# A change to a kernel

A Trainium2 kernel in raw Bass. Each change is traced through the code before it is run; then its result is given, and at the end why.

## The inputs

From the reference program:

~~~python
D_MODEL = 1024
BATCH = 1
SEQ = 256
DEPTH = 1
RW_HEAD_DIM = 64
RW_WIDTH = D_MODEL // 2
RW_HEADS = RW_WIDTH // RW_HEAD_DIM
RW_DECAY_RANK = 64
RW_ICLR_RANK = 64
RW_GATE_RANK = 128
RW_GN_EPS = 64e-5
RET_QK_DIM = 64
RET_QK_WIDTH = D_MODEL // 2
RET_HEADS = RET_QK_WIDTH // RET_QK_DIM
RET_V_DIM = 2 * RET_QK_DIM
RET_V_WIDTH = RET_HEADS * RET_V_DIM
RET_CHUNK = 128
ROPE_BASE = 10000.0
RET_GN_EPS = 1e-5
D_FF = 2816
CONV_WIDTH = 3
RMS_EPS = 1e-6
RW_SIZES = (RW_WIDTH, RW_WIDTH, RW_WIDTH, RW_DECAY_RANK, RW_ICLR_RANK, RW_GATE_RANK)
RET_SIZES = (RET_QK_WIDTH, RET_QK_WIDTH, RET_V_WIDTH, RET_V_WIDTH)
RW_COLS = sum(RW_SIZES)
RET_COLS = sum(RET_SIZES)
IN_SIZES = (RW_COLS, RET_COLS, D_MODEL, D_MODEL)
IN_COLS = sum(IN_SIZES)
DEPTH_2 = 2
N_A_LAYERS = DEPTH_2 // 2
N_B_LAYERS = DEPTH_2 - N_A_LAYERS
SSM_EXPAND = 2
D_INNER = SSM_EXPAND * D_MODEL
SSM_HEAD_DIM = 64
SSM_HEADS = D_INNER // SSM_HEAD_DIM
SSM_GROUPS = 4
SSM_HPG = SSM_HEADS // SSM_GROUPS
def setup_inputs(seed=0):
    out = dict(first_inputs(seed))
    for name, value in second_inputs(seed + 1).items():
        if name != "x":
            out[name + "_2"] = value
    return out
def setup_inputs(seed=0):
    import zlib
    import numpy as np
    out = dict(_drawn_inputs(seed))
    spreads = {}
    factors = {'rw_w2': 8.0,
     'rw_lnx_b': 8.0,
     'ffn_conv_b': 6.115,
     'ssm_conv_b_2': 3.968,
     'kv_norm_w_2': 8.0,
     'k_norm_w_2': 8.0,
     'attn_norm_w_2': 8.0,
     'q_norm_w_2': 8.0,
     'attn_sinks_2': 34.393,
     'ple_norm_w_2': 8.0}
    for name, (base, spread) in spreads.items():
        noise = np.random.default_rng([zlib.crc32(name.encode()), seed]).standard_normal(out[name].shape)
        drawn = base * np.exp(spread * noise) if base else spread * noise
        out[name] = jnp.asarray(drawn.astype(out[name].dtype))
    for name, factor in factors.items():
        out[name] = (out[name] * factor).astype(out[name].dtype)
    return out
~~~

## The kernel

This version passes the check below. Parts that the changes do not touch are left out, as marked.

~~~python
from contextlib import ExitStack
import numpy as np
import concourse.bass as bass
from concourse import mybir
F32 = mybir.dt.float32
F32R = mybir.dt.float32r
I32 = mybir.dt.int32
ALU = mybir.AluOpType
ACT = mybir.ActivationFunctionType
AX = mybir.AxisListType
P = 128
D = 1024
# ... lines 13 to 16 left out
def constants():
# ... lines 18 to 35 left out
    where, at = {}, 0
    for n, a in parts.items():
        where[n] = (at, a.shape[1])
        at += a.shape[1]
    return where, np.concatenate([np.asarray(a, np.float32) for a in parts.values()], axis=1)
# ... lines 41 to 111 left out
def build(nc, io, out, where, ncols):
    ctx = ExitStack()
    with ctx:
# ... lines 115 to 117 left out
        def sem(name):
            if name not in sems:
                sems[name] = ctx.enter_context(nc.semaphore(name))
            return sems[name]
        consts = sb("consts", [P, ncols])
# ... lines 123 to 129 left out
        masks = nc.alloc_sbuf_tensor_at("masks", [P, 4, P], F32R, offset=lora_at)
# ... lines 131 to 140 left out
        def const(name):
            a, n = where[name]
            return consts[:, a:a + n]
        ident = const("ident")
# ... lines 145 to 154 left out
        def sm(at, *shape):
            n = int(np.prod(shape))
            v = small[:, at:at + n]
            if len(shape) == 2:
                v = v.rearrange("p (a b) -> p a b", a=shape[0])
            if len(shape) == 3:
                v = v.rearrange("p (a b c) -> p a b c", a=shape[0], b=shape[1])
            return v
# ... lines 163 to 198 left out
        cbm = postw[:, :].rearrange("p (a b) -> p a b", a=2)
# ... lines 200 to 203 left out
        wT = ar(22528, 2, 8, P)
        eT2 = ar(24576, 2, 512)
# ... lines 206 to 222 left out
        aoT = two(9216, 11264, KT, T)
        ssq, rstd = sm(0, 4), sm(4, 4)
        mean, var, rs8 = sm(8, 2, 32), sm(72, 2, 32), sm(136, 2, 32)
        dtv, adt, acs = sm(200, 2, 32), sm(264, 2, 32), sm(328, 2, 32)
# ... lines 227 to 233 stand in the diff
        fcol = sm(1292, 4)
        halfsq = sm(72, 2)
        rowsw = [ar(6672, D), ar(15360, D)]
        dump = ar(16400, D)
        om = sm(1296, 4)
        den, dsk = sm(1308, 12, 4), sm(1160, 12, 4)
        eps6 = sm(1364, 1)
        keep = sm(1308, 14)
        kwide = ar(21008, 2, 512)
        knorm = sm(72, 2, 8)
        kroot = sm(136, 2, 8)
        mx = sm(1366, 4, 4)
        nsinks = sm(1384, 16)
# ... lines 247 to 294 left out
        def full(eng, key):
            bank, n = use_of[key]
            eng.wait_ge(psum_full[bank], n)
            return PS[bank]
        def empty(ins, key):
            ins.then_inc(psum_emptied[use_of[key][0]], 1)
# ... lines 301 to 320 left out
        STEPS = [(g, n, hf) for g in range(4) for n in range(2) for hf in range(2)]
# ... lines 322 to 327 left out
        def _(pe):
            mm = pe.matmul
# ... lines 330 to 340 left out
            def mm3(out, a, b, start, stop):
                mm(out, a[0], b[0], start=start, stop=False)
                mm(out, a[0], b[1], start=False, stop=False)
                return mm(out, a[1], b[0], start=False, stop=stop)
# ... lines 345 to 521 left out
            for n in range(2):
# ... lines 523 to 540 left out
                for k in range(1, LEVELS):
# ... lines 542 to 551 left out
                    for q in range(2):
                        emptied(pe, ("t1", n, k, q))
                        for key, a, b, bank in ((("x", n, k, q), invT, t1, 2 * q), (("xt", n, k, q), t1, invT, 2 * q + 1)):
# ... lines 555 to 557 left out
                            for e in range(4):
                                hd = 4 * q + e
                                last = mm(ps[:, P * e:P * e + P], a[:, hd, :], b[:, hd, :], start=True, stop=True)
# ... lines 561 to 572 left out
                for p in range(4):
                    if n:
                        mm(ps[:, P * p:P * p + P], zr[:, p, n, 0:P], s0[:, p, :], start=True, stop=False)
                    for o in range(2):
                        hd = 2 * p + o
                        last = mm(ps[:, 64 * hd:64 * hd + 64], mats[:, hd, 2, :], vrow[:, n, 64 * hd:64 * hd + 64],
# ... lines 579 to 583 left out
                for hd in range(8):
                    last = mm(ps[:, 64 * hd:64 * hd + 64], invT[:, hd, :], rhs[:, 64 * hd:64 * hd + 64],
# ... lines 586 to 590 left out
                for p in range(4):
                    if n:
                        mm(ps[:, P * p:P * p + P], zr[:, p, n, P:2 * P], s0[:, p, :], start=True, stop=False)
                    for o in range(2):
                        hd = 2 * p + o
                        c = slice(64 * hd, 64 * hd + 64)
                        mm(ps[:, c], mats[:, hd, 3, :], vrow[:, n, c], start=(n == 0), stop=False)
                        last = mm(ps[:, c], mats[:, hd, 1, :], sa[:, c], start=False, stop=(n == 0 or o == 1))
                fill(last, ("y", n))
                if n == 0:
                    emptied(pe, ("kbT", 0), ("kbT", 1))
                    ps = take(pe, ("st",), 5)
                    for p in range(4):
                        c = slice(P * p, P * p + P)
                        mm(ps[:, c], krow[:, c], vrow[:, 0, c], start=True, stop=False)
                        last = mm(ps[:, c], brow[:, c], sa[:, c], start=False, stop=True)
                    fill(last, ("st",))
                dense(("y", n))
            def scores_of(n):
                for o in range(2):
                    r = slice(64 * o, 64 * o + 64)
                    ps = take(pe, ("s", n, o), 2 + o)
                    for p in range(4):
                        last = mm(ps[:, P * p:P * p + P], kTr[r, p, P * n:P * n + P], qT[r, p, P * n:P * n + P],
                                  start=True, stop=True)
                    fill(last, ("s", n, o))
            def outputs_of(n):
# ... lines 618 to 620 left out
                for g in range(2):
                    ps = take(pe, ("o", n, g), 4 + g)
                    for e in range(2):
                        p = 2 * g + e
                        if n:
                            mm(ps[:, 256 * e:256 * e + 256], qT[:, p, P:2 * P], rst[:, p, :], start=True, stop=False)
                        for o in range(2):
                            hd = 2 * p + o
                            last = mm(ps[:, 256 * e + P * o:256 * e + P * o + P], sT[:, hd, :],
# ... lines 630 to 632 left out
            for g in range(2):
                ps = take(pe, ("R", g), g)
                for e in range(2):
                    p = 2 * g + e
                    last = mm(ps[:, 256 * e:256 * e + 256], kr[:, 0, P * p:P * p + P], vr[:, 0, 256 * p:256 * p + 256],
# ... lines 638 to 709 left out
            for j in range(12):
# ... lines 711 to 724 left out
                if j == 9:
                    pe.wait_ge(sem("adt_ready"), 1)
                    ps = take(pe, ("ac",), 4)
                    for n in range(2):
                        mm(ps[:, 32 * n:32 * n + 32], const("incl"), adt[:, n, :], start=True, stop=True)
                    fill(mm(ps[:, 64:96], const("ones"), adt[:, 0, :], start=True, stop=True), ("ac",))
            def states(g):
                ps = take(pe, ("sst", g), 4 + g % 2)
# ... lines 733 to 745 stand in the diff
                ps = take(pe, ("yd", g, n), 6 + n)
                for e in range(8):
                    hd = 8 * g + e
                    last = mm(ps[:, 64 * e:64 * e + 64], wT[:, n, e, :], xd[:, n, 64 * hd:64 * hd + 64],
                              start=True, stop=True)
                fill(last, ("yd", g, n))
            def carried(g):
                emptied(pe, ("sst", g))
                ps = take(pe, ("yo", g), 6)
                fill(mm(ps[:, :], xbc[:, 20 + g, P:2 * P], ss0[:, g, :], start=True, stop=True), ("yo", g))
# ... lines 756 to 782 left out
            for n in range(2):
                ps = take(pe, ("cb", n), 6 + n)
                for g in range(4):
                    last = mm(ps[:, P * g:P * g + P], xbc[:, 16 + g, P * n:P * n + P], xbc[:, 20 + g, P * n:P * n + P],
                              start=True, stop=True)
                fill(last, ("cb", n))
            emptied(pe, ("bR",))
            pe.wait_ge(sem("xd_ready"), 2)
            states(0)
            states(1)
# ... lines 793 to 799 stand in the diff
            pe.wait_ge(sem("xd_ready"), 3)
            GATES = [(j, half, i) for j in (2, 3) for half in range(2) for i in range(2)][1:]
            for z, (g, n, hf) in enumerate(STEPS):
                if z % 4 == 2 and g:
                    group_turns(g - 1, 0)
# ... lines 805 to 812 left out
                if hf:
# ... lines 814 to 889 left out
                turns(("aoT", i, q), bank, [ao[:, i, P * (4 * q + j):P * (4 * q + j) + P] for j in range(4)])
            def scores(z):
                n, u, o, gh = UNITS[z]
                r = slice(64 * o, 64 * o + 64)
# ... lines 894 to 899 stand in the diff
                for e in range(nh):
                    last = mm(ps[:, w * e:w * e + w], aqT[r, u, nh * gh * n + e, P * n:P * n + P], akT[r, u, 0:w],
                              start=False, stop=(e == nh - 1))
                fill(last, ("as", z))
# ... lines 904 to 906 left out
            def values(z):
# ... lines 908 to 911 left out
                for e in range(nh):
                    for s in range(kt_):
                        last = mm(ps[:, 65 * e:65 * e + 65], aeT[:, z % 2, P * (kt_ * e + s):P * (kt_ * e + s) + P],
# ... lines 915 to 982 left out
        def _(sp):
# ... lines 984 to 988 left out
            for n, (name, w, r0, nk, c0, width) in enumerate(units):
                if n == LOADS:
                    sp.dma_start(consts[:, P:ncols], io["table"][:, P:ncols]).then_inc(sem("consts_landed"), 16)
# ... lines 992 to 1010 left out
        def _(pool):
# ... lines 1012 to 1033 left out
            for n in range(2):
                for k in range(1, LEVELS):
                    if k == 1:
                        pool.wait_ge(sem("mats_ready"), 8 * (n + 1))
                    for q in range(2):
# ... lines 1039 to 1042 left out
                        pool.tensor_tensor(lk[:, 4 * q:4 * q + 4, :], mats[:, 4 * q:4 * q + 4, 0, :],
                                           const(f"off{k}").unsqueeze(1).broadcast_to([P, 4, P]), ALU.mult) \
# ... lines 1045 to 1059 left out
            for g in range(4):
                for i in range(2):
                    part_of = xs[:, i, 512 * g:512 * g + 512].rearrange("p (a b) -> p a b", a=8)
                    pool.tensor_tensor(part_of, part_of, dsk_[:, 8 * g:8 * g + 8].unsqueeze(2).broadcast_to([P, 8, 64]),
# ... lines 1064 to 1069 left out
        def _(act):
            chain = [0]
            def link(ins):
                chain[0] += 1
                ins.then_inc(sem("act_chain"), 1)
                act.wait_ge(sem("act_chain"), chain[0])
            A = act.activation
            split_at = [1]
            def first_upper(half):
# ... lines 1079 to 1083 left out
                A(part(upper, PARTS, 0)[:, c], part(loaded, LOADS, 0)[:, c], ACT.Copy).then_inc(uppers, 1)
            def split_to(name, more=0):
                while split_at[0] <= min(index[name] + more + PARTS - 2, len(units) - 1):
# ... lines 1087 to 1089 left out
                    A(part(upper, PARTS, n), part(loaded, LOADS, n), ACT.Copy).then_inc(uppers, 1)
# ... lines 1091 to 1115 left out
            def row_sums(n, i):
# ... lines 1117 to 1124 left out
                A(rstd[:, i:i + 1], ssq[:, i:i + 1], ACT.Sqrt, scale=1.0 / D, bias=eps6).then_inc(sem("root"), 1)
            def first_sums(i):
# ... lines 1127 to 1129 left out
                A(halfsq[:, i:i + 1], ssq[:, 2 + i:3 + i], ACT.Identity, scale=1.0 / D, bias=eps6).then_inc(sem("sq_half"), 1)
            def other_sums(i):
# ... lines 1132 to 1135 left out
                A(rstd[:, i:i + 1], ssq[:, i:i + 1], ACT.Sqrt, scale=1.0 / D, bias=halfsq[:, i:i + 1]).then_inc(sem("root"), 1)
# ... lines 1137 to 1142 left out
            def post_first(key, n, i):
# ... lines 1144 to 1147 left out
                A(halfsq[:, i:i + 1], ssq[:, z:z + 1], ACT.Identity, scale=1.0 / D, bias=eps6).then_inc(sem("post_half"), 1)
# ... lines 1149 to 1164 left out
            def copy(dst, key, w=512, func=ACT.Copy, part_=P):
                ps = full(act, key)
                empty(A(dst, ps[0:part_, 0:w], func), key)
# ... lines 1168 to 1188 left out
            def dense_out(name, i):
                if name in ("rq", "rk"):
                    copy((qr if name == "rq" else kr)[:, i, :], (name, i))
                elif name[1] == "v":
                    f = int(name[2])
                    copy(vr[:, i, 512 * f:512 * f + 512], (name, i))
                elif name[1] == "g":
                    f = int(name[2])
                    copy(gr[:, i, 512 * f:512 * f + 512], (name, i), func=ACT.Silu)
                else:
                    f = int(name[2])
                    copy(sg[:, i, f // 2, 512 * (f % 2):512 * (f % 2) + 512], (name, i), func=ACT.Sigmoid)
            act.wait_ge(sem("keep_ready"), 1)
            for m, j in enumerate(RW):
                for c in (2 * j, 2 * j + 1):
                    ps = full(act, ("rw", c))
                    A(pr[:, c, 1:257], ps[:, 0:T], ACT.Identity, scale=keep[:, c:c + 1]).then_inc(sem("rw_kept"), 1)
# ... lines 1206 to 1210 left out
                if m == 2:
                    for q in range(2):
                        for name, dst in (("w", ld), ("a", av)):
                            ps = full(act, (name, q))
                            for e in range(2):
                                p = 2 * q + e
                                ins = A(dst[:, p, :], ps[:, T * e:T * e + T], ACT.Sigmoid, bias=pc(f"rw_{name}0", p))
                            empty(ins, (name, q))
                    for p in range(4):
                        act.wait_ge(sem("shifted"), 3 + p)
                        A(ex[:, p, :], pr[:, 4 + p, 1:257], ACT.Square, scale=pc("rw_k_k", p)).then_inc(sem("kk_squared"), 1)
                if m == 3:
# ... lines 1223 to 1225 left out
                    for p in range(4):
                        A(ex2[:, p, :], av[:, p, :], ACT.Identity, scale=pc("rw_k_a", p), bias=om[:, p:p + 1]) \
                            .then_inc(sem("ka"), 1)
                if m == 4:
                    for p in range(4):
                        copy(gT[:, p, :], ("g", p), T)
                    act.wait_ge(sem("knorm_ready"), 1)
                    A(kwide.rearrange("p i (a b) -> p i a b", a=8), kroot.unsqueeze(3).broadcast_to([P, 2, 8, 64]), ACT.Copy) \
                        .then_inc(sem("knorm_wide"), 1)
                if m == 6:
# ... lines 1236 to 1238 left out
                    A(ex3[:, :, :], cc[:, :, :], ACT.Exp, scale=K_DECAY).then_inc(sem("e_done"), 1)
                    full(act, ("ss",))
                    A(ex[:, :, :], ld[:, :, :], ACT.Exp, scale=K_DECAY).then_inc(sem("e_done"), 1)
                    act.wait_ge(sem("fcol_in"), 1)
                    A(fcol[:, :], fcol[:, :], ACT.Exp, scale=K_DECAY).then_inc(sem("f_done"), 1)
# ... lines 1244 to 1246 left out
            A(ex2[:, :, :], cc[:, :, :], ACT.Exp, scale=-K_DECAY).then_inc(sem("e_done"), 1)
            dense("values")
            for i in range(2):
                copy(vrow[:, i, :], ("vT", i))
            dense("decayed")
            copy(krow[:], ("kbT", 0))
            copy(brow[:], ("kbT", 1))
            for n in range(2):
                dense(("L", n), outs_behind=0)
                for k in range(1, LEVELS):
                    for q in range(2):
                        copy(t1[:, 4 * q:4 * q + 4, :], ("t1", n, k, q))
# ... lines 1259 to 1264 left out
                if n:
                    for dst, key in ((qT, "qT"), (kTr, "kTr")):
                        for i in range(2):
                            ps = full(act, (key, i))
                            empty(A(dst[:, :, P * i:P * i + P], ps[:, :].rearrange("p (a b) -> p a b", a=4), ACT.Copy),
                                  (key, i))
                copy(rhs[:], ("rhs", n))
                dense(("rhs", n))
                copy(sa[:], ("sa", n))
                dense(("sa", n))
                copy(yrow[:, n, :], ("y", n))
# ... lines 1276 to 1281 left out
            for n in range(2):
                for g in range(2):
                    copy(orow[:, n, 512 * g:512 * g + 512], ("o", n, g))
# ... lines 1285 to 1293 left out
            A(yrwT[0][:, :, :], yrw[:, :, :], ACT.Copy).then_inc(sem("yrwT_upper"), 1)
# ... lines 1295 to 1313 left out
            def act_upper(j):
                for c in range(2):
                    act.wait_ge(sem("act_product"), 2 * j + c + 1)
                    A(actT[0][:, 2 * j + c, :], acc[:, j % 2, c, :], ACT.Copy).then_inc(sem("actT_upper"), 1)
            for j in range(11):
                for c in range(4):
# ... lines 1320 to 1327 left out
                    A(acc[:, j % 2, c, :], ps[:, 0:T], ACT.Identity, bias=fcb(ch), scale=fcw(2, ch)) \
# ... lines 1329 to 1345 left out
            def z_gate(j):
                for i in range(2):
                    copy(zrow[:, i, 512 * j:512 * j + 512], ("z", j, i), func=ACT.Silu)
            z_gate(0)
            split_to("z0.1", 2)
            def z_tanh(j):
                for i in range(2):
                    ps = full(act, ("z", j, i))
                    A(zrow[:, i, 512 * j:512 * j + 512], ps[:, :], ACT.Tanh, scale=0.5).then_inc(sem("z_tanh"), 1)
# ... lines 1355 to 1360 stand in the diff
                ps = full(act, ("xbc", c))
                if c >= 4:
                    act.wait_ge(sem("xbc_ready"), c - 3)
                A(cacc[:, c % 4, :], ps[:, 0:T], ACT.Identity, bias=scb(c), scale=scw(3, c)).then_inc(sem("stap0"), 1)
                if c >= 1:
                    emptied(act, ("xbc", c - 1))
                    A(xbc[:, c - 1, :], cacc[:, (c - 1) % 4, :], ACT.Silu).then_inc(sem("xbc_ready"), 1)
                if c == 11:
                    copy(dtT[0:32, :], ("dtT",), T, part_=32)
                if c in (9, 13, 17, 22):
                    x_rows((c - 9) // 4)
                if c == 15:
                    act.wait_ge(sem("rowp_landed"), 96)
                    A(arow[:, :], alog, ACT.Exp)
# ... lines 1375 to 1380 stand in the diff
            A(dte[:, :], tot[:, :], ACT.Exp).then_inc(sem("dte_done"), 1)
# ... lines 1382 to 1389 stand in the diff
            z_gate(1)
            split_to("z1.1", 2)
            SPLIT = {2: "z3.1", 4: "so0", 7: "so1", 8: "so2", 11: "so3", 12: "so4", 15: "so5"}
            def group_squares(g, i):
                act.wait_ge(sem("yz_ready"), 2 * g + i + 1)
                A(xd[:, i, 512 * g:512 * g + 512], xs[:, i, 512 * g:512 * g + 512], ACT.Square,
                  accum_out=mean[:, i, g:g + 1]).then_inc(sem("yg_sq"), 1)
            def group_root(g):
                act.wait_ge(sem("yg_sq"), 2 * g + 2)
                A(var[:, :, g], mean[:, :, g], ACT.Sqrt, scale=1.0 / 512, bias=eps6).then_inc(sem("yg_root"), 1)
            def group_upper(g, i):
# ... lines 1401 to 1403 left out
                for j in range(4):
                    a = colat[("ssm_gnorm_w_2", 0)] + 4 * g + j
                    A(ygT[g % 2][0][:, j, P * i:P * i + P], ps[:, P * j:P * j + P], ACT.Identity,
                      scale=cols[:, a:a + 1]).then_inc(sem("yg_upper"), 1)
            def exps_of(z):
                g, n, hf = STEPS[z]
# ... lines 1410 to 1423 stand in the diff
                    split_to(SPLIT[z], -1)
                if z % 4 == 0 and g:
                    group_squares(g - 1, 0)
                if z % 4 == 1 and g:
# ... lines 1428 to 1441 left out
            def embedding_upper(m):
                ps = full(act, ("pT", m))
                A(pT[0][:, :, :], ps[:, :].rearrange("p (a b) -> p a b", a=2), ACT.Copy).then_inc(sem("operand_uppers"), 1)
# ... lines 1445 to 1490 left out
            for i in range(2):
                head_squares(asq[:, i, 512:768], ("kv", i), 256)
                ps = full(act, ("kv", i))
                A(vv[:, i, :, 0:64], ps[:, 256:512].rearrange("p (a b) -> p a b", a=4), ACT.Copy).then_inc(sem("v_rows"), 1)
# ... lines 1495 to 1501 left out
            empty(A(akT[:, :, :], ps[:, :].rearrange("p (a b) -> p a b", a=2), ACT.Copy), ("akT",))
# ... lines 1503 to 1506 left out
            def queries(u):
                for i in range(2):
                    ps = full(act, ("aqT", i, u))
                    empty(A(aqT[:, u, :, P * i:P * i + P], ps[:, :].rearrange("p (a b) -> p a b", a=4), ACT.Copy),
                          ("aqT", i, u))
            def gates(u):
                for i in range(2):
                    copy(ag[:, i, 512 * u:512 * u + 512], ("ain", 2 + u, i), func=ACT.Silu)
            def exps(z):
# ... lines 1516 to 1519 left out
                for e in range(HEADS[z]):
                    ins = A(asb[:, z % 2, w * e:w * e + w], ps[:, w * e:w * e + w], ACT.Exp, bias=mx[:, z % 2, e:e + 1],
                            scale=rs8[:, n, hd + e:hd + e + 1])
                empty(ins, ("as", z))
                A(dsk[:, z, 0:HEADS[z]], dsk[:, z, 0:HEADS[z]], ACT.Exp).then_inc(sem("sink_exp"), 1)
# ... lines 1525 to 1528 left out
            for z in range(12):
# ... lines 1530 to 1551 left out
                copy(aeT[:, z % 2, :], ("eT", z))
# ... lines 1553 to 1571 left out
        def _(ve):
            chain = [0]
            def link(ins):
                chain[0] += 1
                ins.then_inc(sem("ve_chain"), 1)
                ve.wait_ge(sem("ve_chain"), chain[0])
            TT, TS, STT = ve.tensor_tensor, ve.tensor_scalar, ve.scalar_tensor_tensor
            mul, add, sub, mx_ = ALU.mult, ALU.add, ALU.subtract, ALU.max
            def bc(a, *shape):
                return a.broadcast_to(list(shape))
            def four(ps, a=4):
                return ps[:, :].rearrange("p (a b) -> p a b", a=a)
            split_at, xl, lowered = [1], [0], [0]
            def first_lower(half):
                ve.wait_ge(uppers, half + 1)
                c = slice(1024 * half, 1024 * half + 1024)
                TT(part(lower, LOADS, 0)[:, c], part(loaded, LOADS, 0)[:, c], part(upper, PARTS, 0).bitcast(F32)[:, c], sub) \
                    .then_inc(lowers, 1)
            def split_to(name, more=0):
                while split_at[0] <= min(index[name] + more + PARTS - 2, len(units) - 1):
                    n = split_at[0]
                    ve.wait_ge(uppers, n + 2)
                    TT(part(lower, LOADS, n), part(loaded, LOADS, n), part(upper, PARTS, n).bitcast(F32), sub) \
# ... lines 1595 to 1621 left out
            def scale(n, i, x, w, r0=0):
# ... lines 1623 to 1640 left out
            def columns_lower(n, x, w, i, first=0, last=4):
                for key, _, k0, m in pieces(n, i)[first:last]:
# ... lines 1643 to 1645 left out
                    for k in range(m):
                        c = (slice(None), k0 + k, slice(P * i, P * i + P))
                        STT(out=x[1][c], in0=ps[:, P * k:P * k + P], scalar=pc(w, k0 + k), in1=x[0][c].bitcast(F32),
                            op0=mul, op1=sub).then_inc(sem("xT_lower_ready" if x is xT else "xT2_lower_ready"), 1)
# ... lines 1650 to 1660 left out
            def post_join(key, m, i):
# ... lines 1662 to 1664 left out
                STT(out=h[:, i, :], in0=tmph[:, i, :], scalar=rstd[:, 2 + i:3 + i], in1=h[:, i, :], op0=mul, op1=add)                     .then_inc(sem("h_ready"), 1)
# ... lines 1666 to 1706 left out
            def angles():
# ... lines 1708 to 1713 left out
                TS(angn[:, :, :], angn[:, :, :], magic, None, sub).then_inc(sem("turns_counted"), 1)
            def angles_left():
# ... lines 1716 to 1725 left out
                TS(angn[:, :, :], angn[:, :, :], 3.1415925, -3.1415925, ALU.min, mx_).then_inc(sem("angles"), 1)
# ... lines 1727 to 1801 left out
            incl = const("incl")
# ... lines 1803 to 1830 left out
            def centre(x, sq, i, w, eps, c0=0):
# ... lines 1832 to 1837 left out
                TS(var[:, i, c], var[:, i, c], 1.0 / w, eps, mul, add).then_inc(sem("gn_var"), 1)
# ... lines 1839 to 1842 left out
            for n in range(2):
# ... lines 1844 to 1856 left out
                TT(invT[:, :, :], mats[:, :, 0, :], bc(const("off0").unsqueeze(1), P, 8, P), mul).then_inc(sem("inv_masked"), 1)
                emptied(ve, ("L", n, 0), ("L", n, 1))
                ve.wait_ge(sem("inv_masked"), n + 1)
                TT(inv[:, :, :], inv[:, :, :], bc(ident.unsqueeze(1), P, 8, P), add).then_inc(sem("inv_halves"), 1)
                ve.wait_ge(sem("inv_halves"), n + 1)
                TT(invT[:, :, :], invT[:, :, :], bc(ident.unsqueeze(1), P, 8, P), add).then_inc(sem("inv_start"), 1)
                dense(("L", n))
                ve.wait_ge(sem("inv_start"), n + 1)
                for k in range(1, LEVELS):
                    for q in range(2):
                        for key, dst in ((("x", n, k, q), inv), (("xt", n, k, q), invT)):
# ... lines 1868 to 1872 left out
                            empty(TT(d, d, four(ps), add), key)
# ... lines 1874 to 1891 left out
                if n == 0:
                    ps = full(ve, ("st",))
                    empty(TT(s0[:, :, :], four(ps), bc(const("blk").unsqueeze(1), P, 4, P), mul), ("st",))
                    emptied(ve, ("st",))
                    ve.wait_ge(sem("f_done"), 1)
                    for p in range(4):
                        ins = TS(s0[:, p, :], s0[:, p, :], fcol[:, p:p + 1], None, mul)
# ... lines 1899 to 1905 left out
            def rope_products(x, n, tab, t1_, t2_):
                TT(t1_, x, bc(cosd[:, tab, :].unsqueeze(1), P, n, 64), mul)
                TT(t2_[:, :, 0:32], x[:, :, 32:64], bc(sind[:, tab, 0:32].unsqueeze(1), P, n, 32), mul)
                return TT(t2_[:, :, 32:64], x[:, :, 0:32], bc(sind[:, tab, 32:64].unsqueeze(1), P, n, 32), mul)
            for g in range(2):
                ps = full(ve, ("R", g))
                empty(TT(rst[:, 2 * g:2 * g + 2, :], four(ps, 2), bc(const("blkret").unsqueeze(1), P, 2, 256), mul),
                      ("R", g))
            dense("R")
            for n in range(2):
                for o in range(2):
# ... lines 1917 to 1920 left out
                    for p in range(4):
                        hd = 2 * p + o
                        ins = STT(out=sT[:, hd, :], in0=ps[:, P * p:P * p + P], scalar=float(GAMMA[hd] ** -128.0),
                                  in1=incl, op0=mul, op1=mul)
# ... lines 1925 to 1931 left out
            for i in range(2):
                TT(x[:, i, :, :], x[:, i, :, :], bc(rs8[:, i, 8:16].unsqueeze(2), P, 8, 64), mul).then_inc(sem("y_rows"), 1)
            def output_norm(i):
# ... lines 1935 to 1939 left out
                link(TT(x[:, i, :, :], x[:, i, :, :], bc(rs8[:, i, 0:8].unsqueeze(2), P, 8, P), mul))
# ... lines 1941 to 1945 left out
            for i in range(2):
                ps = full(ve, ("yT", i))
                for p in range(4):
                    ins = TS(yrw[:, p, P * i:P * i + P], ps[:, P * p:P * p + P], pc("rw_lnx_w", p), pc("rw_lnx_b", p),
# ... lines 1950 to 1958 left out
            TT(yrwT[1][:, :, :], yrw[:, :, :], yrwT[0][:, :, :].bitcast(F32), sub).then_inc(sem("yrwT_ready"), 1)
# ... lines 1960 to 1996 left out
            def weighed_angles():
                ve.wait_ge(sem("rowp_landed"), 96)
                for tabs, w in ((slice(0, 2), kn_), (slice(2, 4), qn)):
                    n2 = slice(2, 4)
                    link(TT(cosd[:, tabs, :], cosd[:, n2, :], bc(w.unsqueeze(1), P, 2, 64), mul))
                    link(TT(sind[:, tabs, 0:32], sind[:, n2, 0:32], bc(w[:, 32:64].unsqueeze(1), P, 2, 32), mul))
                    link(TT(sind[:, tabs, 32:64], sind[:, n2, 32:64], bc(w[:, 0:32].unsqueeze(1), P, 2, 32), mul))
            weighed_angles()
            def act_lower(j):
                for c in range(2):
                    ve.wait_ge(sem("actT_upper"), 2 * j + c + 1)
                    TT(actT[1][:, 2 * j + c, :], acc[:, j % 2, c, :], actT[0][:, 2 * j + c, :].bitcast(F32), sub) \
                        .then_inc(sem("act_ready"), 1)
            for j in range(11):
                b = j % 2
                for c in range(4):
# ... lines 2013 to 2019 left out
                    for tap in (1, 0):
                        sft = 2 - tap
                        a = acc[:, b, c, sft:T]
                        ins = STT(out=a, in0=ps[:, 0:T - sft], scalar=fcw(tap, ch), in1=a, op0=mul, op1=add)
# ... lines 2024 to 2041 left out
            split_to("z0.0")
            ve.wait_ge(sem("h_ready"), 4)
            row_scale(2, 1, rowsw[1])
            lower_rows(2, 1, xT)
# ... lines 2046 to 2052 stand in the diff
            ve.nop().then_inc(sem("masks_ready"), 1)
            split_to("z0.1", 2)
            def step_sizes():
                ps = full(ve, ("dt",))
                ve.wait_ge(sem("rowp_landed"), 96)
                d2 = ps[:, 0:T].rearrange("p (a b) -> p a b", a=2)[:, :, 0:32]
                empty(TT(dtv[:, :, :], d2, bc(dtb.unsqueeze(1), P, 2, 32), add), ("dt",))
                emptied(ve, ("dt",))
                link(TS(acs[:, :, :], dtv[:, :, :], -1.0, None, mul))
                TT(adt[:, :, :], dtv[:, :, :], acs[:, :, :], ALU.min).then_inc(sem("dt_in"), 1)
                link(TS(dtv[:, :, :], dtv[:, :, :], 0.0, None, mx_))
            def step_logs():
                ve.wait_ge(sem("dt_log"), 1)
                link(TT(dtv[:, :, :], dtv[:, :, :], adt[:, :, :], add))
                link(TS(arow, arow, -1.0, None, mul))
                TT(adt[:, :, :], dtv[:, :, :], bc(arow.unsqueeze(1), P, 2, 32), mul).then_inc(sem("adt_ready"), 1)
            def step_sums():
# ... lines 2070 to 2076 stand in the diff
            for c in range(24):
                if c % 2 == 1 and c < 23:
                    split_to(f"xbc{c // 2}", 2)
                ps = full(ve, ("xbc", c))
                ve.wait_ge(sem("stap0"), c + 1)
                for sft in (1, 2, 3):
                    a = cacc[:, c % 4, sft:T]
                    ins = STT(out=a, in0=ps[:, 0:T - sft], scalar=scw(3 - sft, c), in1=a, op0=mul, op1=add)
# ... lines 2085 to 2094 left out
            def step_rows(i):
                emptied(ve, *[("xsT", i, q) for q in range(4)])
                TT(hv(xd[:, i, :]), hv(xs[:, i, :]), bc(dtv[:, i, :].unsqueeze(2), P, 32, 64), mul) \
                    .then_inc(sem("xd_ready"), 1)
            step_rows(0)
            ve.wait_ge(sem("dte_done"), 2)
            ve.wait_ge(sem("xd_ready"), 1)
            TT(hv(xdd[:]), hv(xd[:, 0, :]), bc(dte.unsqueeze(2), P, 32, 64), mul).then_inc(sem("xd_ready"), 1)
# ... lines 2103 to 2108 stand in the diff
            split_to("z1.1", 2)
            SPLIT = {2: "z3.1", 4: "so0", 7: "so1", 8: "so2", 11: "so3", 12: "so4", 15: "so5"}
            def weigh(z):
                g, n, hf = STEPS[z]
                emptied(ve, ("bc", z))
                if g:
                    full(ve, ("yd", g - 1, n))
                TT(wT[:, n, 4 * hf:4 * hf + 4, :], eT2[:, z % 2, :].rearrange("p (a b) -> p a b", a=4),
                   bc(cbm[:, n, P * g:P * g + P].unsqueeze(1), P, 4, P), mul).then_inc(sem("wT_ready"), 1)
            def gated(g, i):
                c = slice(512 * g, 512 * g + 512)
                emptied(ve, ("z", g, i))
                if g < 2:
                    ins = TT(xs[:, i, c], xs[:, i, c], zrow[:, i, c], mul)
                else:
                    ins = STT(out=xs[:, i, c], in0=xs[:, i, c], scalar=0.5, in1=zrow[:, i, c], op0=mul, op1=mul)
                ins.then_inc(sem("yz_ready"), 1)
            def gate_rows(j):
                for i in range(2):
# ... lines 2128 to 2130 left out
                    empty(STT(out=zrow[:, i, c], in0=zrow[:, i, c], scalar=1.0, in1=ps[:, :], op0=add, op1=mul), ("z", j, i))
# ... lines 2132 to 2137 left out
            def scale_carried(g):
                e8 = lambda a: a.rearrange("p (a b) -> p a b", a=8)
                ps = full(ve, ("yo", g))
                empty(TT(e8(xdd[:, 512 * g:512 * g + 512]), e8(ps[:, :]),
                         bc(eac[:, 8 * g:8 * g + 8].unsqueeze(2), P, 8, 64), mul), ("yo", g))
# ... lines 2143 to 2146 left out
            def group_scale(g):
                ve.wait_ge(sem("yg_root"), g + 1)
                link(ve.reciprocal(var[:, :, g], var[:, :, g]))
                for i in range(2):
                    c = slice(512 * g, 512 * g + 512)
                    TS(xs[:, i, c], xs[:, i, c], var[:, i, g:g + 1], None, mul).then_inc(sem("yg_rows"), 1)
            def group_lower(g, i):
                ve.wait_ge(sem("yg_upper"), 8 * g + 4 * i + 4)
                ps = full(ve, ("gT", g, i))
                for j in range(4):
                    a = colat[("ssm_gnorm_w_2", 0)] + 4 * g + j
                    c = (slice(None), j, slice(P * i, P * i + P))
                    ins = STT(out=ygT[g % 2][1][c], in0=ps[:, P * j:P * j + P], scalar=cols[:, a:a + 1],
                              in1=ygT[g % 2][0][c].bitcast(F32), op0=mul, op1=sub)
# ... lines 2161 to 2164 left out
            for z, (g, n, hf) in enumerate(STEPS):
# ... lines 2166 to 2194 left out
            def embedding_lower(m):
# ... lines 2196 to 2198 left out
                empty(TT(pT[1][:, :, :], four(ps, 2), pT[0][:, :, :].bitcast(F32), sub), ("pT", m))
# ... lines 2200 to 2208 left out
            def embed(m):
# ... lines 2210 to 2217 left out
                scale(n, 0, xT, *w)
# ... lines 2219 to 2221 left out
                scale(n, 1, xT, *w)
# ... lines 2223 to 2247 left out
            scale(4, 0, xT, "attn_norm_w_2")
# ... lines 2249 to 2254 left out
            scale(4, 1, xT, "attn_norm_w_2")
# ... lines 2256 to 2258 left out
            def head_sums(sq, heads_, count, done, scale_):
# ... lines 2260 to 2263 left out
                TS(var[:, :, heads_], var[:, :, heads_], scale_ / 64, scale_ * 1e-6, mul, add).then_inc(sem("hn_in"), 1)
# ... lines 2265 to 2267 left out
            def key_rows():
                ve.wait_ge(sem("v_rows"), 2)
                for i in range(2):
                    ps = full(ve, ("kv", i))
                    empty(TT(heads(kvr[:, i, 0:256], 4), heads(ps[:, 0:256], 4),
                             bc(rs8[:, i, 16:20].unsqueeze(2), P, 4, 64), mul), ("kv", i))
# ... lines 2274 to 2392 left out
def kernel(**inputs):
# ... lines 2394 to 2396 left out
    where, table = constants()
# ... lines 2398 to 2406 left out
~~~

## The check

Each version is built for the chip and then run in the instruction-level simulator with its race detector on. The run must end, and the outputs must be finite and agree with the reference within bounds. A version can fail by a data race, a semaphore race, a deadlock, NaN or inf, wrong values, a read of memory that it has not written, or a refusal by the build. The simulator fills memory that was never written with NaN and refuses most reads of bytes that still belong to an earlier tile.

## Change 1, to the kernel above

~~~diff
--- before.py
+++ after.py
@@ -227,7 +227,7 @@
         tot, dte, eac = sm(392, 32), sm(424, 32), sm(456, 32)
         arow = sm(488, 32)
         dtT = lora[:, 1, 0:T]
-        nacs = sm(136, 2, 32)
+        later = consts[:, where["off0"][0]:where["off0"][0] + 8 * P].rearrange("p (a b c) -> p a b c", a=2, b=4)
         ang, cosd, sind = sm(520, 4, 32), sm(648, 4, 64), sm(904, 4, 64)
         angn = sm(1160, 4, 32)
         posf = sm(1288, 4)
@@ -733,13 +733,10 @@
                 fill(mm(ps[:, :], bR[:, P * g:P * g + P], xdd[:, 512 * g:512 * g + 512], start=True, stop=True), ("sst", g))
             def spread(z):
                 g, n, hf = STEPS[z]
+                pe.wait_ge(sem("later_steps"), 4 * z + 4)
                 ps = take(pe, ("bc", z), 4 + z % 2)
-                mm(ps[:, :].rearrange("p (a b) -> p a b", a=4), masks[:, 0, :],
-                   masks[:, 1, :].unsqueeze(1).broadcast_to([P, 4, P]), start=True, stop=False)
                 for e in range(4):
-                    hd = 8 * g + 4 * hf + e
-                    last = mm(ps[:, P * e:P * e + P], adt[:, n, hd:hd + 1].to_broadcast([P, P]), const("incl"),
-                              start=False, stop=(e == 3))
+                    last = mm(ps[:, P * e:P * e + P], later[:, z % 2, e, :], const("incl"), start=True, stop=True)
                 fill(last, ("bc", z))
             def diagonal(g, n):
                 pe.wait_ge(sem("wT_ready"), 4 * g + 2 * n + 2)
@@ -793,7 +790,6 @@
             z_piece(1, 1, 1)
             states(2)
             states(3)
-            pe.wait_ge(sem("masks_ready"), 1)
             spread(0)
             z_piece(2, 0, 0)
             spread(1)
@@ -894,6 +890,8 @@
                 nh, w = (4, P) if n == 0 else (2, 2 * P)
                 emptied(pe, ("aqT", 0, u), ("aqT", 1, u))
                 ps = take(pe, ("as", z), 4 + z % 2)
+                if z == 0:
+                    pe.wait_ge(sem("masks_ready"), 1)
                 hidden = masks[:, 3, :] if n == 0 else masks[:, 2:4, :].rearrange("p a b -> p (a b)")
                 mm(ps[:, :].rearrange("p (a b) -> p a b", a=nh), masks[:, 0, :],
                    hidden.unsqueeze(1).broadcast_to([P, nh, w]), start=True, stop=False)
@@ -1355,6 +1353,14 @@
             def x_rows(q):
                 for i in range(2):
                     copy(xs[:, i, 512 * q:512 * q + 512], ("xsT", i, q))
+            def later_steps(z):
+                g, n, hf = STEPS[z]
+                if z >= 2:
+                    full(act, ("bc", z - 2))
+                for e in range(4):
+                    hd = 8 * g + 4 * hf + e
+                    A(later[:, z % 2, e, :], masks[:, 1, :].bitcast(F32), ACT.Copy, scale=adt[:, n, hd:hd + 1]) \
+                        .then_inc(sem("later_steps"), 1)
             for c in range(24):
                 if c % 2 == 1 and c < 23:
                     split_to(f"xbc{c // 2}", 2)
@@ -1375,6 +1381,12 @@
                     act.wait_ge(sem("dt_in"), 1)
                     link(A(adt[:, :, :], adt[:, :, :], ACT.Exp))
                     A(adt[:, :, :], adt[:, :, :], ACT.Ln, bias=1.0).then_inc(sem("dt_log"), 1)
+                if c == 19:
+                    act.wait_ge(sem("masks_ready"), 1)
+                    act.wait_ge(sem("adt_ready"), 1)
+                    later_steps(0)
+                if c == 20:
+                    later_steps(1)
             emptied(act, ("xbc", 23))
             A(xbc[:, 23, :], cacc[:, 3, :], ACT.Silu).then_inc(sem("xbc_ready"), 1)
             act.wait_ge(sem("dte_in"), 1)
@@ -1382,8 +1394,6 @@
             A(eac[:, :], acs[:, 1, :], ACT.Exp).then_inc(sem("dte_done"), 1)
             copy(bR[:], ("bR",))
             split_to("xbc11", 2)
-            for n in range(2):
-                copy(cbm[:, n, :], ("cb", n))
             split_to("z1.0", 2)
             for g in range(4):
                 copy(ss0[:, g, :], ("sst", g))
@@ -1410,14 +1420,14 @@
                 ps = full(act, ("bc", z))
                 if z >= 2:
                     act.wait_ge(sem("wT_ready"), z - 1)
-                for e in range(4):
-                    hd = 8 * g + 4 * hf + e
-                    ins = A(eT2[:, z % 2, P * e:P * e + P], ps[:, P * e:P * e + P], ACT.Exp, bias=nacs[:, n, hd:hd + 1])
-                empty(ins, ("bc", z))
+                empty(A(eT2[:, z % 2, :], ps[:, :], ACT.Exp), ("bc", z))
             exps_of(0)
+            later_steps(2)
             for z, (g, n, hf) in enumerate(STEPS):
                 if z < 15:
                     exps_of(z + 1)
+                if z < 13:
+                    later_steps(z + 3)
                 if z == 4:
                     z_tanh(2)
                 if z in SPLIT:
@@ -2046,7 +2056,7 @@
             split_to("z0.1")
             split_to("z0.1", 1)
             ve.tensor_copy(masks[:, 0, :], ident).then_inc(sem("mask_parts"), 1)
-            TS(masks[:, 1, :], const("incl"), 1.0, 2.0 ** 100, sub, mul).then_inc(sem("mask_parts"), 1)
+            TS(masks[:, 1, :], const("incl"), 1.0, -1.0, sub, mul).then_inc(sem("mask_parts"), 1)
             TS(masks[:, 2, :], const("strict"), 1.0, 2.0 ** 100, sub, mul).then_inc(sem("mask_parts"), 1)
             TS(masks[:, 3, :], const("strict"), -(2.0 ** 100), None, mul).then_inc(sem("mask_parts"), 1)
             ve.wait_ge(sem("mask_parts"), 4)
@@ -2070,7 +2080,6 @@
                 ps = full(ve, ("ac",))
                 v = ps[:, 0:64].rearrange("p (a b) -> p a b", a=2)
                 link(ve.tensor_copy(acs[:, :, :], v))
-                link(TS(nacs[:, :, :], v, -1.0, None, mul))
                 empty(TT(tot, ps[:, 64:96], acs[:, 0, :], sub), ("ac",))
                 emptied(ve, ("ac",))
                 ve.nop().then_inc(sem("dte_in"), 1)
@@ -2103,6 +2112,11 @@
             split_to("xbc11", 2)
             step_rows(1)
             split_to("z1.0", 2)
+            for n in range(2):
+                ps = full(ve, ("cb", n))
+                ins = TT(cbm[:, n, :].rearrange("p (a b) -> p a b", a=4), four(ps),
+                         bc(const("incl").unsqueeze(1), P, 4, P), mul)
+                empty(ins, ("cb", n))
             for g in range(4):
                 full(ve, ("sst", g))
             emptied(ve, ("cb", 0), ("cb", 1))
~~~

### Trace

1. The diff, in order.
 - `nacs` is dropped. `later` is added, a view of 8*128 = 1024 columns of `consts` from `off0`, shaped [P, 2, 4, P].
 - `spread` loses the mask matmul. It waits `later_steps` for 4z+4 and issues four matmuls into bank 4 + z%2.
 - PE's `masks_ready` wait moves from before `spread(0)` into `scores(0)`.
 - ACT gains `later_steps(z)`, called at c = 19, at c = 20, after `exps_of(0)`, and for z+3 in the loop.
 - ACT loses the `cbm` copies. `exps_of` becomes one 512-wide Exp without bias.
 - VE writes `masks[:, 1]` as 1 - incl, drops `nacs`, and writes `cbm` from banks 6 and 7 multiplied by `incl`.

2. Is the arithmetic still the same? The old bank held acs[t] from `adt` broadcast against `incl`, with bias -acs[s] and -2^100 where incl[s,t] = 0. So incl[k,t] = 1 for k <= t. The new `masks[:, 1]` is (incl - 1) * -1, which is 1 for k > m. A matmul gives lhsT.T @ rhs, so out[s,t] = sum of adt[k] over s < k <= t. That is acs[t] - acs[s] for t >= s, and 0 for t < s. Exp gives 1 at the hidden places. `cb` has B (`xbc[16 + g]`) stationary and C moving, so its rows are s and its columns t. Multiplying `cbm` by `incl` zeroes exactly the hidden places. `adt` is the step times `-arow`, hence not positive, and Exp cannot overflow. The same product results.

3. Matmul flags: four `start=True, stop=True` matmuls share a bank at columns 0, 128, 256 and 384. The Trainium skill's PSUM page says a first matmul clears bits over the whole bank and not the data. None of the four accumulates, so each keeps its own columns.

4. Who writes `later` before PE reads it? Each `later_steps` call adds 4 on ACT. At c = 19, z = 0 brings the count to 4; at c = 20, z = 1 brings it to 8; after `exps_of(0)`, z = 2 brings it to 12. Loop z = 0 gives z = 3 (16), and loop z = 12 gives z = 15 (64). `spread(0)` waits 4, `spread(1)` 8, `spread(15)` 64. One engine increments the semaphore, and the PSUM page calls ACT's queue strict FIFO. The counts agree.

5. Can `later_steps(z)` overwrite a slot PE still reads? Slot z%2 was last read by `spread(z - 2)`, and `full(act, ("bc", z - 2))` waits for the fill attached to its last matmul. MATMULs complete in program order, so all four reads are over. For z = 15 the wait is for `("bc", 13)`, which `exps_of(13)` in the same loop trip had already awaited. Closed.

6. Do ACT's own inputs arrive? `masks_ready` comes from a VE nop after `mask_parts` reaches 4, and those increments sit on the four mask writes. `adt_ready` sits on the VE instruction that writes the final `adt`. Both waits precede `later_steps(0)`. The scale is a [P,1] fp32 operand, and bias and scale pointers are what ACTIVATE takes. `ACT.Copy` is multiplied by scale in the affine step, and the bitcast keeps the 4-byte size.

7. Does the `adt_ready` wait at c = 19 hang ACT? PE itself waits for it at `j == 9`, before xbc 20 exists, so VE's `step_logs` must run by its own c = 19. VE's c = 19 needs `stap0` at 20 and the split for `xbc9`. ACT has issued both earlier in c = 19, ahead of the new wait. `step_logs` needs `dt_log`, issued at c = 15. ACT is therefore released. The call site of `step_logs` is left out, but PE's wait bounds it.

8. Does the step loop deadlock? `spread(z + 2)` already needed bank 4 + z%2 emptied by `exps_of(z)`. `later_steps(z + 2)` follows that Exp directly on ACT, with only a wait on an already filled bank. At z = 0: Exp 0, later 2, then spread 2. At z = 12: `exps_of(13)`, later 15. No new cycle arises.

9. `eT2` and `wT`: the single Exp covers 512 columns of slot z%2 and its increment marks the bank empty. For z >= 2 the `wT_ready` wait for z - 1 still covers `weigh(z - 2)`. VE's `emptied(ve, ("bc", z))` orders the read after it.

10. Are the `cbm` writes ordered before `weigh`, now on the same engine? The increments from `empty(ins, ("cb", n))` sit on the two TT instructions, and the kept `emptied(ve, ("cb", 0), ("cb", 1))` waits for both. That covers the same-queue read after write which the skill's Vector page warns of. One operand is PSUM and the other SBUF, which is legal for VE.

11. Can moving the `cb` evacuation to VE stall PE? PE issues `cb`, the bR wait, xd 2, states 0 and 1, then `z_piece(1, 1, 1)`. VE reaches `cb` after `step_rows(1)` and `split_to("z1.0", 2)`. That split needs ACT's uppers, and ACT no longer waits for `cb` ahead of them. The other z1 pieces come before `cb` on PE, so unit z1.0 can be released without a `cb` evacuation. VE evacuates before it waits for any `sst`. No cycle is visible.

12. Earlier readers of `cbm`'s bytes (`postw`): `cb` fills after PE consumed `xbc`, whose Silu sits on ACT behind its earlier work. Any earlier reads by ACT are therefore over when VE writes.

13. Does `later` destroy a constant still needed? `off0` and its successors are read in the first layer by pool and VE, and the xbc products come after everything built on those reads. The order of parts and the value of LEVELS are left out, so the last of the 1024 columns cannot be named. `incl` lying there would be fatal, but no printed line shows it. `ones` is read at `j == 9`, ahead of the xbc 20 fill that ACT awaits before c = 20.

14. Removed `nacs`: `tot` still reads `acs` after a `link`, and `dte_in` follows `emptied`. PE's next printed use of `masks` is `scores`, which has the moved wait.

15. Weighing: no printed line fails. The riskiest new access is ACT's write of `later` over `consts`; `full(act, ("bc", z - 2))` closes its reuse, while its extent rests on the unprinted table order. The forecast is a pass.

Verdict before the run: it passes the check (chance of passing: 82 in 100).

### Result

The version passed the check. It also gave the right result on a Trainium2 chip.

## Why change 1 passed

A near version produced NaN or inf:

~~~text
NonfiniteError: dt.float32@bank4_set:[[512, 128], [1, 128]]_acted has 1449 nonfinite elements, 8.843994140625%
~~~

From that version to this one (the hunks that bear on the fault; 5 others are left out):

~~~diff
--- before.py
+++ after.py
@@ -734,9 +734,8 @@
             def spread(z):
                 g, n, hf = STEPS[z]
+                pe.wait_ge(sem("later_steps"), 4 * z + 4)
                 ps = take(pe, ("bc", z), 4 + z % 2)
                 for e in range(4):
-                    hd = 8 * g + 4 * hf + e
-                    last = mm(ps[:, P * e:P * e + P], adt[:, n, hd:hd + 1].to_broadcast([P, P]), const("incl"),
-                              start=True, stop=True)
+                    last = mm(ps[:, P * e:P * e + P], later[:, z % 2, e, :], const("incl"), start=True, stop=True)
                 fill(last, ("bc", z))
             def diagonal(g, n):
@@ -1354,4 +1354,12 @@
                 for i in range(2):
                     copy(xs[:, i, 512 * q:512 * q + 512], ("xsT", i, q))
+            def later_steps(z):
+                g, n, hf = STEPS[z]
+                if z >= 2:
+                    full(act, ("bc", z - 2))
+                for e in range(4):
+                    hd = 8 * g + 4 * hf + e
+                    A(later[:, z % 2, e, :], masks[:, 1, :].bitcast(F32), ACT.Copy, scale=adt[:, n, hd:hd + 1]) \
+                        .then_inc(sem("later_steps"), 1)
             for c in range(24):
                 if c % 2 == 1 and c < 23:
@@ -1407,12 +1421,12 @@
                 if z >= 2:
                     act.wait_ge(sem("wT_ready"), z - 1)
-                for e in range(4):
-                    hd = 8 * g + 4 * hf + e
-                    ins = A(eT2[:, z % 2, P * e:P * e + P], ps[:, P * e:P * e + P], ACT.Exp, bias=nacs[:, n, hd:hd + 1])
-                empty(ins, ("bc", z))
+                empty(A(eT2[:, z % 2, :], ps[:, :], ACT.Exp), ("bc", z))
             exps_of(0)
+            later_steps(2)
             for z, (g, n, hf) in enumerate(STEPS):
                 if z < 15:
                     exps_of(z + 1)
+                if z < 13:
+                    later_steps(z + 3)
                 if z == 4:
                     z_tanh(2)
@@ -2043,5 +2057,5 @@
             split_to("z0.1", 1)
             ve.tensor_copy(masks[:, 0, :], ident).then_inc(sem("mask_parts"), 1)
-            TS(masks[:, 1, :], const("incl"), 1.0, 2.0 ** 100, sub, mul).then_inc(sem("mask_parts"), 1)
+            TS(masks[:, 1, :], const("incl"), 1.0, -1.0, sub, mul).then_inc(sem("mask_parts"), 1)
             TS(masks[:, 2, :], const("strict"), 1.0, 2.0 ** 100, sub, mul).then_inc(sem("mask_parts"), 1)
             TS(masks[:, 3, :], const("strict"), -(2.0 ** 100), None, mul).then_inc(sem("mask_parts"), 1)
@@ -2115,7 +2128,6 @@
                 if g:
                     full(ve, ("yd", g - 1, n))
-                STT(out=wT[:, n, 4 * hf:4 * hf + 4, :], in0=eT2[:, z % 2, :].rearrange("p (a b) -> p a b", a=4), scalar=1.0,
-                    in1=bc(cbm[:, n, P * g:P * g + P].unsqueeze(1), P, 4, P), op0=ALU.min, op1=mul) \
-                    .then_inc(sem("wT_ready"), 1)
+                TT(wT[:, n, 4 * hf:4 * hf + 4, :], eT2[:, z % 2, :].rearrange("p (a b) -> p a b", a=4),
+                   bc(cbm[:, n, P * g:P * g + P].unsqueeze(1), P, 4, P), mul).then_inc(sem("wT_ready"), 1)
             def gated(g, i):
                 c = slice(512 * g, 512 * g + 512)
~~~

The riskiest place is the exponent at pairs with t < s, where `acs[t] - acs[s]` is not negative and can be large.

In the passing version, `TS(masks[:, 1, :], const("incl"), 1.0, -1.0, sub, mul)` gives 1 only for k > s. `later` scales it by `adt[k]`, so the matmul with `incl` sums `adt[k]` over s < k <= t: non-positive for visible pairs, an empty sum of 0 for hidden ones. Every Exp result is at most 1, and `cbm`, multiplied by `incl`, zeroes the hidden ones.

The near version put the broadcast `adt` through `incl` without the mask matmul, then ran `ACT.Exp, bias=nacs[:, n, hd:hd + 1]` on 128 columns per head. Hidden pairs kept a positive exponent and overflowed. Its `op0=ALU.min` clamp in `weigh` comes only after `eT2` is written.

The message names an activation result of a 128-column read of bank 4. The likely instruction is that Exp for an even z. 1449 of 16384 elements is 8.844 percent, the printed share. The rule comes from the message: a nonfinite activation result fails, even where a later clamp may hide it. No chip run of the near version is shown.

The trace in hindsight. The forecast was right. Step 2 decided it: "0 for t < s" together with "`adt` is ... not positive, and Exp cannot overflow" is exactly what the near version lacked. 

Several closings rested on left-out lines: step 7 on where `step_logs` is called and on how `j == 9` lies against the xbc fills, step 11 on the pieces PE issues before `cb`, step 12 on `postw`'s earlier users, step 13 on the table order. Step 13 places the read of `ones` only ahead of c = 20, while slot 0 of `later` is already written at c = 19. The pass settles these doubts for the simulator, and the chip run gave the right result.

To carry over. When a decay mask moves from before the exponential to after it, check that the exponent itself is bounded at the hidden places; a later clamp or zero factor does not stop the Exp from writing inf.
